# A change to a kernel

A Trainium2 kernel in raw Bass. Each change is traced through the code before it is run; then its result is given, and at the end why.

## The inputs

From the reference program:

~~~python
D_MODEL = 2048
BATCH = 1
SEQ = 256
DEPTH = 1
MIX_WIDTH = D_MODEL
ATTN_WIDTH = MIX_WIDTH // 2
SSM_WIDTH = MIX_WIDTH - ATTN_WIDTH
ATTN_HEAD_DIM = 128
ATTN_HEADS = ATTN_WIDTH // ATTN_HEAD_DIM
MOBA_BLOCK = 256
MOBA_TOPK = 3
Q_CHUNK = 32
SSM_HEAD_DIM = 64
SSM_HEADS = SSM_WIDTH // SSM_HEAD_DIM
SSM_GROUPS = 2
SSM_HEADS_PER_GROUP = SSM_HEADS // SSM_GROUPS
SSM_STATE = 128
SSM_CONV = 4
SSD_CHUNK = 128
XBC_WIDTH = SSM_WIDTH + 2 * SSM_GROUPS * SSM_STATE
IN_COLS = 3 * ATTN_WIDTH + SSM_WIDTH + XBC_WIDTH + SSM_HEADS
SPLIT_POINTS = (ATTN_WIDTH, 2 * ATTN_WIDTH, 3 * ATTN_WIDTH,
                3 * ATTN_WIDTH + SSM_WIDTH, 3 * ATTN_WIDTH + SSM_WIDTH + XBC_WIDTH)
D_FF = 5632
FFN_CONV = 3
EPS = 1e-6
ATTN_WIDTH_2 = D_MODEL // 2
HEAD_DIM_ATTN = 128
N_HEADS_ATTN = ATTN_WIDTH_2 // HEAD_DIM_ATTN
DILATION_PATTERNS = ((128, 1), (512, 4), (2048, 16))
RET_WIDTH = D_MODEL // 2
N_HEADS_RET = 4
RET_V_DIM = RET_WIDTH // N_HEADS_RET
RET_CHUNK = 128
def setup_inputs(seed=0):
    out = dict(first_inputs(seed))
    for name, value in second_inputs(seed + 1).items():
        if name != "x":
            out[name + "_2"] = value
    return out
def setup_inputs(seed=0):
    import zlib
    import numpy as np
    out = dict(_drawn_inputs(seed))
    spreads = {}
    factors = {'norm1_w': 2.876,
     'q_norm_w': 8.0,
     'k_norm_w': 8.0,
     'ssm_conv_b': 3.1,
     'ssm_norm_w': 4.646,
     'norm2_w': 4.511,
     'ffn_conv_b': 4.483,
     'norm_gain_2': 8.0,
     'b_ada_2': 4.977,
     'ret_decay_logit_f_2': 21.984,
     'final_gain_2': 23.03,
     'ret_decay_logit_b_2': 26.032}
    for name, (base, spread) in spreads.items():
        noise = np.random.default_rng([zlib.crc32(name.encode()), seed]).standard_normal(out[name].shape)
        drawn = base * np.exp(spread * noise) if base else spread * noise
        out[name] = __import__('jax').numpy.asarray(drawn.astype(out[name].dtype))
    for name, factor in factors.items():
        out[name] = (out[name] * factor).astype(out[name].dtype)
    return out
~~~

## The kernel

This version passes the check below. Parts that the changes do not touch are left out, as marked.

~~~python
from contextlib import ExitStack
import concourse.bass as bass
from concourse import mybir
F32 = mybir.dt.float32
F32R = mybir.dt.float32r
ALU = mybir.AluOpType
ACT = mybir.ActivationFunctionType
AX_X = mybir.AxisListType.X
P = 128
S = 256
D = 2048
DT = D // P
# ... lines 13 to 16 left out
FF_TILES = 44
FF_GROUPS = FF_TILES // 4
# ... lines 19 to 21 left out
LEAD = 4
B_IN, B_OUT, B_FF = 0, 11, 15
B_IN2 = B_FF + 3 * FF_GROUPS
B_OUT2 = B_IN2 + 14
BLOCKS = B_OUT2 + 4
G_IN, G_OUT, G_FF = 0, 11, 15
G_IN2 = G_FF + 6 * FF_GROUPS
G_OUT2 = G_IN2 + 14
# ... lines 30 to 49 left out
def build(nc, xT, weights, w_dt, w_ada, c_rows, params, const1, const2, outT):
    ctx = ExitStack()
    with ctx:
        at = [(nc.sbuf_base + 127) // 128 * 128]
        def place(name, shape, dtype=F32, offset=None):
# ... lines 55 to 57 left out
            if offset is None:
# ... lines 59 to 64 left out
        X, _ = place("X", [P, DT, S])
# ... lines 66 to 101 left out
        SQY = [buf[:, :, :, :].rearrange("p a b s -> p (a b) s") for buf in (PTS1, SB1)]
# ... lines 103 to 105 left out
        CG, o = place("CG", [P, 4, S], offset=o)
# ... lines 107 to 109 left out
        SQX2, o = place("SQX2", [P, 2, 4, S], offset=o)
        ah2, o = place("ah2", [P, 4, S], F32R, offset=o)
        al2, o = place("al2", [P, 4, S], F32R, offset=o)
        TH, _ = place("TH", [P, 8, S], offset=area)
        QB, o = place("QB", [P, 56, S], offset=ada_at)
        c2, o = place("c2", [P, 6, 2, S], offset=o)
        DM, o = place("DM", [P, RET_HEADS, 2, S], offset=o)
        SB2, o = place("SB2", [P, 2, 2, S], offset=o)
        PTS2, o = place("PTS2", [P, 2, 2, S], offset=o)
        VS2, o = place("VS2", [P, 2, 2, P], offset=o)
        assert o <= nc.sbuf_usable_end, (o, nc.sbuf_usable_end)
        E12 = SB2
        SQR = c2[:, 2:4, :, :]
        SQX4, _ = place("SQX4", [P, 2, 4, S], offset=ada_at)
        PS = ctx.enter_context(nc.psum_tensor("PS", [P, 8, 512], F32))
        def col(name, i=0, n=1):
# ... lines 126 to 133 stand in the diff
        def acc_tiles(par):
            return PS[:, 2 * par:2 * par + 2, :].rearrange("p b (t s) -> p (b t) s", t=2)
        s_prm, s_cst, s_x = sem("s_prm"), sem("s_cst"), [sem(f"s_x{c}") for c in range(len(X_PARTS))]
        s_raw = [sem(f"s_raw{j}") for j in range(RAW)]
        s_hi = sem("s_hi")
        s_lo = sem("s_lo")
        s_used = sem("s_used")
        s_warm = sem("s_warm")
        s_evac = sem("s_evac")
        s_gh, s_gl = sem("s_gh"), sem("s_gl")
        s_mask, s_wdt, s_c2, s_out = sem("s_mask"), sem("s_wdt"), sem("s_c2"), sem("s_out")
        s_ready = sem("s_ready")
        s_sq, s_sum, s_ss, s_root, s_rb = (sem("s_sq"), sem("s_sum"), sem("s_ss"), sem("s_root"), sem("s_rb"))
        s_dve, s_act = sem("s_dve"), sem("s_act")
        s_base, s_tap, s_silu = sem("s_base"), sem("s_tap"), sem("s_silu")
        s_fbase, s_ftap, s_fsilu, s_prod, s_ah, s_al = (sem("s_fbase"), sem("s_ftap"), sem("s_fsilu"),
                                                       sem("s_prod"), sem("s_ah"), sem("s_al"))
# ... lines 151 to 169 left out
        s_fold, s_own, s_near, s_far = sem("s_fold"), sem("s_own"), sem("s_near"), sem("s_far")
# ... lines 171 to 174 left out
        def _(sp):
            for j in range(RAW):
                if j < len(X_PARTS):
                    part = slice(*X_PARTS[j])
                    sp.dma_start(X[:, part, :], xT[:, part, :]).then_inc(s_x[j], 16)
# ... lines 180 to 185 left out
            for q, signal, count in ((1, s_fin, 1), (2, s_fin, 2), (0, s_pool, 1), (3, s_fin, 4)):
                sp.wait_ge(signal, count)
                sp.dma_start(outT[:, 4 * q:4 * q + 4, :], X[:, 4 * q:4 * q + 4, :]).then_inc(s_out, 16)
            sp.wait_ge(s_out, 64)
        @block.gpsimd
        def _(pool):
# ... lines 192 to 203 left out
            x = X[:, 0:4, :]
            pool.tensor_tensor(x, x, rb[:, :].unsqueeze(1).to_broadcast([P, 4, S]), ALU.mult).then_inc(s_pool, 1)
        @block.scalar
        def _(act):
            links = [0]
            def link(ins):
                links[0] += 1
                ins.then_inc(s_act, 1)
                act.wait_ge(s_act, links[0])
            def split(blk, j):
                blk, j = blk + j // RAW, j % RAW
                act.wait_ge(s_raw[j], blk * 16 + 16)
                act.wait_ge(s_used, blk * RAW + j + 1)
                act.activation(whi[:, j % SPLIT, :], raw[:, j, :], ACT.Copy).then_inc(s_hi, 1)
            def group(blk):
                for j in range(8):
                    split(blk, LEAD + j)
            def squares(k, c, buf):
                if c >= 2:
                    act.wait_ge(s_sum, SUMS[k] + c - 1)
                if c < 3 or k < 2:
                    act.activation(buf[:, (c > 0) * 1, :, :], X[:, 4 * c:4 * c + 4, :], ACT.Square).then_inc(s_sq, 1)
# ... lines 226 to 232 stand in the diff
                        gained(12 + t, SQUARES[k] + 4 + t)
            def gained(t, squared):
                act.wait_ge(s_sq, squared)
                act.activation(X[:, t, :], X[:, t, :], ACT.Copy, scale=col("final", t)).then_inc(s_gain, 1)
            def root(k, n):
                act.wait_ge(s_ss, k + 1)
                act.activation(rb[:, :], PS[:, 4, 0:S], ACT.Sqrt, bias=col("eps"), scale=1.0 / n).then_inc(s_root, 1)
            def column_root(k):
                act.wait_ge(s_ss, k + 1)
                act.activation(rcol[:, k - 2, :], PS[:, 2 * late_par[k - 2], 0:2], ACT.Sqrt, bias=col("eps"),
                               scale=1.0 / D).then_inc(s_rcol, 1)
            def scaled_hi(name, first, end):
                for t in range(first, end):
                    act.activation(gh[:, t, :], X[:, t, :], ACT.Copy, scale=col(name, t)).then_inc(s_gh, 1)
# ... lines 247 to 250 left out
            for u in range(DT // 2):
# ... lines 252 to 254 left out
                for t in (2 * u, 2 * u + 1):
                    act.activation(gh[:, t, :], X[:, t, :], ACT.Copy, scale=col("norm1", t)).then_inc(s_gh, 1)
                if u < 4:
                    split(B_IN, u)
# ... lines 259 to 273 left out
            def gate_silu(buf, at, evac, signal):
                act.wait_ge(s_evac, evac)
                act.activation(buf[:, at:at + 4, :], buf[:, at:at + 4, :], ACT.Silu).then_inc(signal, 1)
            def head_squares(h):
# ... lines 278 to 283 left out
                act.activation(PTS1[:, h % 2, :, :], QKVZ[:, q:q + 5:4, :], ACT.Square).then_inc(s_nsq, 1)
# ... lines 285 to 319 left out
                    act.activation(gh[:, 8 + h, :], QB[:, ZA2 + h, :], ACT.Copy).then_inc(s_ahi, 1)
            def attention_slot(n, b, h0, layer):
                for h in range(h0, h0 + 4):
                    step = n - (b + 2 * (h - h0))
                    if 0 <= step < 6:
                        attention(step, h, layer)
            def converted(k, buf, a, b):
                src = a + 2 * k if k < 4 else b + 2 * (k - 4)
                act.activation(gh[:, 2 * k:2 * k + 2, :], buf[:, src:src + 2, :], ACT.Copy).then_inc(s_gh, 1)
            def slot1(n):
                if n < 4:
                    squares(0, n, SQX1)
# ... lines 332 to 338 stand in the diff
                    if j < 4:
                        ssm_base(g, j)
                    if j == 6:
                        ssm_silu(g)
                if n == 10:
                    act.wait_ge(s_sp, 1)
                    act.activation(DTW[:, 2, :], DTW[:, 1, :], ACT.Exp, scale=-1.0).then_inc(s_spe, 1)
                    act.activation(small[:, 168:169], col("a_log"), ACT.Exp).then_inc(s_spe, 1)
# ... lines 347 to 353 stand in the diff
                    act.wait_ge(s_crow, 16)
                    act.activation(c_act[:, :], c_act[:, :], ACT.Silu).then_inc(s_c, 1)
                if n == 33:
                    gate_silu(QKVZ, Z, G_IN + 4 + 2, s_z)
                if n == 41:
                    gate_silu(QKVZ, Z + 4, G_IN + 5 + 2, s_z)
                if 35 <= n < 35 + SSM_HEADS:
                    h = n - 35
                    act.wait_ge(s_e, 3 * h + 3)
                    act.activation(EM[:, h % 3, :, :], EM[:, h % 3, :, :], ACT.Exp).then_inc(s_ex, 1)
                for g in range(2):
                    if n == 53 + g:
                        act.wait_ge(s_yo, 16)
                        act.activation(SQY[g], QKVZ[:, Z + 4 * g:Z + 4 * g + 4, :], ACT.Square).then_inc(s_ysq, 1)
# ... lines 368 to 382 left out
            for n in range(IN_SLOTS):
                split(B_IN, LEAD + n)
                slot1(n)
            for s in range(32):
                split(B_OUT, LEAD + s)
                slot1(IN_SLOTS + s)
                if s in (13, 15, 23, 31):
                    c = (13, 15, 23, 31).index(s)
                    act.wait_ge(s_evac, G_OUT + c + 3)
                    squares(1, c, SQX2)
# ... lines 393 to 395 left out
            def ffn_base(i, val):
                src, dst = (UV, CV) if val else (UG, CG)
                for t in range(4):
                    k = (i * 4 + t + (FF_TILES if val else 0)) * 4 + AT["ffn_conv"]
                    act.activation(dst[:, t, :], src[:, t, 2:2 + S], ACT.Identity, bias=prm[:, bass.ds(k, 1)],
                                   scale=prm[:, bass.ds(k + 3, 1)]).then_inc(s_fbase, 1)
            def ffn_silu(i):
                act.wait_ge(s_ftap, i * 16 + 8)
                act.activation(CG[:, :, :], CG[:, :, :], ACT.Silu).then_inc(s_fsilu, 1)
            def ffn_hi(i, hi=ah):
                act.wait_ge(s_prod, i + 1)
                act.activation(hi[:, :, :], CG[:, :, :], ACT.Copy).then_inc(s_ah, 1)
            group(B_FF)
            root(1, D)
            split(B_FF + 1, LEAD)
            act.wait_ge(s_evac, G_FF + 1 + 2)
            ffn_base(0, False)
            for j in range(1, 8):
                split(B_FF + 1, LEAD + j)
            act.wait_ge(s_evac, G_FF + 2 + 2)
            ffn_base(0, True)
            def ffn(i):
                blk = i * 3 + (B_FF - 1)
                grp = i * 6 + (G_FF - 4)
                split(blk, LEAD)
                ffn_silu(i - 1)
                for j in range(1, 4):
                    split(blk, LEAD + j)
                ffn_hi(i - 1)
                for j in range(4, 8):
                    split(blk, LEAD + j)
                split(blk + 1, LEAD)
                act.wait_ge(s_evac, grp + 3)
                ffn_base(i, False)
                for j in range(1, 8):
                    split(blk + 1, LEAD + j)
                split(blk + 2, LEAD)
                act.wait_ge(s_evac, grp + 4)
# ... lines 434 to 442 stand in the diff
                ffn(i)
            ffn(last)
            for d in range(4):
                if d < 3:
                    split(B_IN2 - 1, LEAD + 2 * d)
                    split(B_IN2 - 1, LEAD + 2 * d + 1)
                    act.wait_ge(s_evac, G_IN2 - 4 + d + 3)
                squares(2, d, SQX2)
            column_root(2)
            for t in range(DT):
                act.wait_ge(s_h, t + 1)
                act.activation(gh[:, t, :], TH[:, t % 8, :], ACT.Identity, bias=modT[:, t:t + 1]).then_inc(s_gh, 1)
                if t in TURNS:
                    split(B_IN2 - 1, LEAD + 6 + TURNS.index(t))
            act.dma_start(c2[:, :, :, :], const2).then_inc(s_c2, 16)
            def slot2(n):
                if n in (16, 17):
                    gate_silu(QB, ZA2 + 4 * (n - 16), G_IN2 + 2 + 2, s_zs)
                if n in (32, 33):
                    gate_silu(QB, ZR2 + 4 * (n - 32), G_IN2 + 4 + 2, s_zs)
# ... lines 463 to 471 left out
                for r in range(RET_HEADS):
# ... lines 473 to 479 left out
                    if step == 3:
# ... lines 481 to 483 left out
                        act.activation(SQR[:, r % 2, :, :], QB[:, VR2 + 2 * r:VR2 + 2 * r + 2, :], ACT.Square
# ... lines 485 to 495 left out
            for n in range(IN2_SLOTS):
                if n >= len(TURNS) - 2:
                    split(B_IN2, LEAD + n)
                if n % 8 == 7:
                    g = n // 8
                    act.wait_ge(s_used, 8 * B_IN2 + n + 1 + SPLIT)
                    act.activation(QB[:, 4 * g:4 * g + 4, :], acc_tiles((G_IN2 + g) % 2), ACT.Copy).then_inc(s_evac, 1)
                slot2(n)
            for s in range(32):
                if s < 28:
                    split(B_OUT2, LEAD + s)
                slot2(IN2_SLOTS + s)
                if s in (13, 15, 23, 31):
# ... lines 509 to 511 left out
                    squares(3, c, SQX4)
                    if c < 3:
                        for t in range(4 * c, 4 * c + 4):
                            gained(t, SQUARES[3] + c + 1)
# ... lines 516 to 519 left out
        def _(dve):
            links = [0]
            def link(ins):
                links[0] += 1
                ins.then_inc(s_dve, 1)
                dve.wait_ge(s_dve, links[0])
            def split(blk, j):
                blk, j = blk + j // RAW, j % RAW
                dve.wait_ge(s_hi, blk * RAW + j + 1)
                dve.tensor_tensor(wlo[:, j % SPLIT, :], raw[:, j, :], whi[:, j % SPLIT, :].bitcast(F32),
                                  ALU.subtract).then_inc(s_lo, 1)
            def group(blk):
                for j in range(8):
                    split(blk, LEAD + j)
            def finished(last, grp):
                dve.wait_ge(s_used, last + 1 + SPLIT)
                dve.wait_ge(s_evac, grp + 2)
            def add_to_x(last, grp, par, first):
                finished(last, grp)
                x = X[:, first:first + 4, :]
                dve.tensor_tensor(x, acc_tiles(par), x, ALU.add).then_inc(s_evac, 1)
            def scaled_lo(base, name, first, end):
                for t in range(first, end):
                    dve.wait_ge(s_gh, base + t + 1)
                    dve.scalar_tensor_tensor(gl[:, t, :], X[:, t, :], col(name, t), gh[:, t, :].bitcast(F32),
                                             ALU.mult, ALU.subtract).then_inc(s_gl, 1)
            def sum_chunk(k, c, buf):
                dve.wait_ge(s_sq, SQUARES[k] + c + 1)
                if c > 1:
                    dve.wait_ge(s_sum, SUMS[k] + c - 1)
                dve.tensor_tensor(buf[:, 0, :, :], buf[:, 0, :, :], buf[:, 1, :, :], ALU.add).then_inc(s_sum, 1)
            def fold(k, c, buf):
# ... lines 552 to 561 stand in the diff
                dve.wait_ge(s_spread, k - 1)
            def inverse_root(k):
                dve.wait_ge(s_root, k + 1)
                dve.reciprocal(rb[:, :], rb[:, :]).then_inc(s_rb, 1)
            dve.sem_inc(s_evac, 2)
            dve.wait_ge(s_prm, 16)
            for u in range(DT // 2):
                for t in (2 * u, 2 * u + 1):
                    dve.wait_ge(s_gh, t + 1)
                    dve.scalar_tensor_tensor(gl[:, t, :], X[:, t, :], col("norm1", t), gh[:, t, :].bitcast(F32),
                                             ALU.mult, ALU.subtract).then_inc(s_gl, 1)
                if u < 4:
                    split(B_IN, u)
# ... lines 575 to 580 left out
            def ssm_taps(g, t):
                w = 5 * (4 * g + t)
                dve.wait_ge(s_base, 4 * g + t + 1)
                for k in range(3):
                    if k:
                        dve.wait_ge(s_tap, 12 * g + 3 * t + k)
                    dve.scalar_tensor_tensor(conv_acc[:, t, :], U[:, 4 * g + t, 2 - k:2 - k + S],
                                             col("ssm_conv", w + 3 - k), conv_acc[:, t, :], ALU.mult, ALU.add
# ... lines 589 to 594 left out
            def dt_steps(n):
                if n == 10:
                    dve.wait_ge(s_dtp, 1)
                    link(dve.tensor_tensor(W[0][:, 0:S], PS[:, 5, 0:S], rb[:, :], ALU.mult))
                    dve.tensor_scalar(W[0][:, 0:S], W[0][:, 0:S], col("dt_bias"), None, ALU.add)
                    link(dve.tensor_copy(W[0][:, S:], col("decay", 0, 8)))
                    dve.scalar_tensor_tensor(W[1], W[0], -1.0, W[0], ALU.mult, ALU.max).then_inc(s_sp, 1)
                if n == 11:
                    dve.wait_ge(s_spe, 1)
                    dve.tensor_scalar(W[3], W[2], 1.0, None, ALU.add).then_inc(s_sp, 1)
                    dve.wait_ge(s_sp, 2)
                    link(dve.tensor_scalar(W[1], W[3], 1.0, None, ALU.is_equal))
                if n == 12:
                    link(dve.scalar_tensor_tensor(W[5], W[3], -1.0, W[1], ALU.add, ALU.add))
                    link(dve.reciprocal(W[5], W[5]))
                if n == 13:
                    dve.wait_ge(s_spl, 1)
                    link(dve.tensor_tensor(W[4], W[4], W[1], ALU.add))
                    link(dve.tensor_tensor(W[4], W[4], W[5], ALU.mult))
                if n == 14:
                    link(dve.tensor_tensor(W[4], W[4], W[2], ALU.mult))
                    link(dve.scalar_tensor_tensor(small[:, 248:256], W[0][:, S:], 0.0, W[4][:, S:], ALU.min, ALU.subtract))
                    link(dve.scalar_tensor_tensor(W[1][:, 0:S], W[0][:, 0:S], 0.0, W[4][:, 0:S], ALU.max, ALU.add))
# ... lines 618 to 624 stand in the diff
            NB = small[:, 176:224].rearrange("p (k h) -> p k h", k=3)
            def bias_steps():
                dve.wait_ge(s_ac, 1)
                dve.wait_ge(s_at, 1)
                dve.tensor_scalar(NB[:, 0, :], PS[:, 7, 0:16], -1.0, None, ALU.mult)
                link(dve.tensor_scalar(NB[:, 2, :], PS[:, 7, 16:32], -1.0, None, ALU.mult))
                dve.tensor_tensor(NB[:, 1, :], PS[:, 7, 32:48], NB[:, 0, :], ALU.add).then_inc(s_nb, 1)
            def spread_x(j):
                dve.wait_ge(s_xt, j + 1)
                if j == 0:
                    dve.wait_ge(s_dts, 2)
                for c in range(2):
# ... lines 637 to 646 left out
            def decay(h):
# ... lines 648 to 652 left out
                for k in range(3):
                    lo = P if k else 0
                    dve.tensor_scalar(EM[:, h % 3, k, :], PS[:, 4 + h % 2, lo:lo + P], NB[:, k, h:h + 1], 0.0,
                                      ALU.add, ALU.min).then_inc(s_e, 1)
# ... lines 657 to 661 left out
            def ssm_out(j):
# ... lines 663 to 666 left out
                dve.scalar_tensor_tensor(YB[:, j % 2, :], U[:, j, 3:3 + S], col("d_skip", j), PS[:, 6 + j % 2, 0:S],
                                         ALU.mult, ALU.add).then_inc(s_yo, 1)
                dve.wait_ge(s_yo, 2 * j + 1)
                dve.tensor_tensor(QKVZ[:, Z + j, :], YB[:, j % 2, :], QKVZ[:, Z + j, :], ALU.mult).then_inc(s_yo, 1)
            def ssm_norm(g):
                dve.wait_ge(s_yrt, g + 1)
                link(dve.reciprocal(YB[:, g, :], YB[:, g, :]))
# ... lines 674 to 677 left out
            def head_norm(h):
                dve.wait_ge(s_nrt, h + 1)
                link(dve.reciprocal(SB1[:, h % 2, :, :], SB1[:, h % 2, :, :]))
# ... lines 681 to 684 left out
            def attention(step, h, layer):
                H = layer * HEADS + h
                SB = SB2 if layer else SB1
                if step == 0:
                    if layer:
                        if h >= 2:
                            dve.wait_ge(s_pt, H - 1)
                        link(dve.scalar_tensor_tensor(SB[:, h % 2, :, :], c2[:, 0, :, :], -2.0 ** -(h + 1),
                                                      c2[:, 1, :, :], ALU.mult, ALU.add))
# ... lines 694 to 698 left out
                    dve.scalar_tensor_tensor(SB[:, h % 2, :, :], PS[:, 4, :].rearrange("p (c d) -> p c d", c=2),
                                             SCALE, SB[:, h % 2, :, :] if layer else mask[:, :, :],
                                             ALU.mult, ALU.add).then_inc(s_sb, 1)
# ... lines 702 to 704 left out
                if step == 1:
                    k = 2 * (h % 2)
                    dve.wait_ge(s_exp, 2 * H + 2)
                    link(dve.reciprocal(small[:, 8 + k:10 + k], small[:, 4 + k:6 + k]))
# ... lines 709 to 728 left out
            def converted(k, before, buf, a, b):
                src = a + 2 * k if k < 4 else b + 2 * (k - 4)
                dve.wait_ge(s_gh, before + k + 1)
                dve.tensor_tensor(gl[:, 2 * k:2 * k + 2, :], buf[:, src:src + 2, :], gh[:, 2 * k:2 * k + 2, :].bitcast(F32),
                                  ALU.subtract).then_inc(s_gl, 1)
            def slot1(n):
                if 1 <= n < 4:
                    sum_chunk(0, n, SQX1)
                if n == 3:
                    fold(0, 3, SQX1)
                if n == 5:
                    dve.wait_ge(s_wdth, 1)
                    dve.tensor_tensor(wdt_l[:, :], wdt_f[:, :], wdt_h[:, :].bitcast(F32), ALU.subtract).then_inc(s_wdtl, 1)
                if n == 6:
                    inverse_root(0)
                    dve.wait_ge(s_rb, 1)
                    dve.wait_ge(s_ready, 1)
                g, j = n // 8 - 1, n % 8
# ... lines 747 to 753 stand in the diff
                if n in (32, 33):
                    masked(n - 32)
                if 34 <= n < 34 + SSM_HEADS:
                    decay(n - 34)
                if 35 <= n < 35 + SSM_HEADS:
                    weigh(n - 35)
                if 38 <= n < 54 and n % 2 == 0:
                    ssm_out((n - 38) // 2)
                if n in (56, 57):
                    ssm_norm(n - 56)
                if n in (60, 62, 64, 66):
                    head_norm((n - 60) // 2)
# ... lines 766 to 772 left out
            for n in range(IN_SLOTS):
                split(B_IN, LEAD + n)
# ... lines 775 to 782 left out
            for s in range(32):
                split(B_OUT, LEAD + s)
                slot1(IN_SLOTS + s)
                if s in (13, 15, 23, 31):
                    c = (13, 15, 23, 31).index(s)
                    add_to_x(8 * B_OUT + s, G_OUT + c, (G_OUT + c) % 2, 4 * c)
                    if 0 < c < 3:
                        sum_chunk(1, c, SQX2)
# ... lines 791 to 795 left out
            def ffn_evac(last, grp, par, dst):
                finished(last, grp)
                dve.tensor_tensor(dst[:, :, 2:2 + S], acc_tiles(par), rb[:, :].unsqueeze(1).to_broadcast([P, 4, S]),
                                  ALU.mult).then_inc(s_evac, 1)
            def ffn_taps(i, val, t):
                src, dst = (UV, CV) if val else (UG, CG)
                k = (i * 4 + t + (FF_TILES if val else 0)) * 4 + AT["ffn_conv"]
                n = 4 if val else 0
                dve.wait_ge(s_fbase, i * 8 + (n + t + 1))
                dve.scalar_tensor_tensor(dst[:, t, :], src[:, t, 1:1 + S], prm[:, bass.ds(k + 2, 1)], dst[:, t, :],
                                         ALU.mult, ALU.add).then_inc(s_ftap, 1)
                dve.wait_ge(s_ftap, i * 16 + (2 * (n + t) + 1))
                dve.scalar_tensor_tensor(dst[:, t, :], src[:, t, 0:S], prm[:, bass.ds(k + 1, 1)], dst[:, t, :],
                                         ALU.mult, ALU.add).then_inc(s_ftap, 1)
            def ffn_product(i):
                dve.wait_ge(s_fsilu, i + 1)
                dve.wait_ge(s_ftap, i * 16 + 16)
                dve.tensor_tensor(CG[:, :, :], CG[:, :, :], CV[:, :, :], ALU.mult).then_inc(s_prod, 1)
            def ffn_lo(i, hi=ah, lo=al):
                dve.wait_ge(s_ah, i + 1)
                dve.tensor_tensor(lo[:, :, :], CG[:, :, :], hi[:, :, :].bitcast(F32), ALU.subtract).then_inc(s_al, 1)
            for j in range(8):
                split(B_FF, LEAD + j)
                if j == 1:
                    sum_chunk(1, 3, SQX2)
                    fold(1, 3, SQX2)
# ... lines 822 to 825 left out
            split(B_FF + 1, LEAD)
            for j in range(1, 8):
                split(B_FF + 1, LEAD + j)
                if 2 <= j < 6:
                    ffn_taps(0, False, j - 2)
            ffn_evac(8 * B_FF + 15, G_FF + 1, (G_FF + 1) % 2, UV)
            for t in range(4):
                ffn_taps(0, True, t)
            last = FF_GROUPS - 1
# ... lines 835 to 839 left out
            def ffn(i, ada=False):
# ... lines 841 to 843 left out
                for j in range(8):
                    split(blk, LEAD + j)
                    if j == 1:
                        ffn_product(i - 1)
                    if j == 5:
                        ffn_lo(i - 1)
                    if ada and j in (0, 3, 6):
                        ada_tile(i, j // 3)
                ffn_evac(unit + 7, grp, G_FF % 2, UG)
                for j in range(8):
                    split(blk + 1, LEAD + j)
                    if 2 <= j < 6:
                        ffn_taps(i, False, j - 2)
                    if ada and j in (0, 6, 7):
                        ada_tile(i, 3 + (0, 6, 7).index(j))
# ... lines 859 to 871 stand in the diff
                ffn(i, True)
            for i in range(1 + ADA_TILES // ADA_STEP, FF_GROUPS):
                ffn(i)
            dve.wait_ge(s_ada, ADA_TILES)
# ... lines 876 to 896 stand in the diff
            column_inverse(2)
            for t in range(DT + 1):
                if t < DT:
                    if t >= 8:
                        dve.wait_ge(s_gl, 2 * DT + 10 + t - 7)
                    dve.scalar_tensor_tensor(TH[:, t % 8, :], X[:, t, :], modT[:, 16 + t:17 + t], spread(2),
                                             ALU.mult, ALU.mult).then_inc(s_h, 1)
                if t:
                    k = t - 1
                    dve.wait_ge(s_gh, 2 * DT + 6 + k + 1)
                    dve.scalar_tensor_tensor(gl[:, k, :], TH[:, k % 8, :], modT[:, k:k + 1], gh[:, k, :].bitcast(F32),
                                             ALU.add, ALU.subtract).then_inc(s_gl, 1)
                    if k in TURNS:
                        split(B_IN2 - 1, LEAD + 6 + TURNS.index(k))
            def decays(r):
# ... lines 912 to 918 left out
                dve.tensor_tensor(DM[:, r, :, :], E12[:, 0, :, :], E12[:, 1, :, :], ALU.add).then_inc(s_dm, 1)
# ... lines 920 to 931 left out
            def gated(r):
                dve.wait_ge(s_rrt, r + 1)
                link(dve.reciprocal(VS2[:, r % 2, :, :], VS2[:, r % 2, :, :]))
# ... lines 935 to 955 left out
            for n in range(IN2_SLOTS):
                if n >= len(TURNS) - 2:
                    split(B_IN2, LEAD + n)
                slot2(n)
            for s in range(32):
                if s < 28:
                    split(B_OUT2, LEAD + s)
                slot2(IN2_SLOTS + s)
                if s in (13, 15, 23, 31):
                    c = (13, 15, 23, 31).index(s)
                    if c == 3:
                        fold(3, 2, SQX4)
                    else:
                        finished(8 * B_OUT2 + s, G_OUT2 + c)
                    for t in range(4):
                        k = 4 * c + t
                        acc = acc_tiles((G_OUT2 + c) % 2)
                        if c == 3:
                            acc = own
                            if t < 3:
                                dve.wait_ge(s_own, 3 + t + 1)
                            else:
                                finished(8 * B_OUT2 + s, G_OUT2 + c)
# ... lines 979 to 985 stand in the diff
                    if 0 < c < 3:
                        sum_chunk(3, c, SQX4)
            column_inverse(3)
            dve.wait_ge(s_gain, 15)
            for first, tiles in ((4, 4), (8, 4), (12, 3)):
                x = X[:, first:first + tiles, :]
                dve.tensor_tensor(x, x, spread(3).unsqueeze(1).to_broadcast([P, tiles, S]), ALU.mult).then_inc(s_fin, 1)
            dve.scalar_tensor_tensor(X[:, 15, :], X[:, 15, :], col("final", 15), spread(3), ALU.mult, ALU.mult
                                     ).then_inc(s_fin, 1)
        @block.tensor
        def _(pe):
            def product(b, out, tiles, first, last, hi, lo, apart=False, ready=None):
                for half in range(2):
                    kt = tiles[half]
                    if ready is not None:
                        pe.wait_ge(s_gl, ready(kt))
                    for t in range(4):
                        w = slice(512 * half + P * t, 512 * half + P * t + P)
                        pe.matmul(out[:, t, :], whi[:, b, w], hi[:, kt, :], start=first and half == 0 and (apart or t % 2 == 0),
                                  stop=False, skip_group_check=True)
                        pe.matmul(out[:, t, :], whi[:, b, w], lo[:, kt, :], start=False, stop=False,
                                  skip_group_check=True)
                        mm = pe.matmul(out[:, t, :], wlo[:, b, w], hi[:, kt, :], start=False, stop=last and half == 1,
                                       skip_group_check=True)
                mm.then_inc(s_used, 1)
            def group(unit, j0, units, grp, par, hi, lo, need):
                pe.wait_ge(s_evac, grp + 1)
                for u in range(units):
                    pe.wait_ge(s_lo, unit + (u + 1))
                    if need is not None:
                        pe.wait_ge(s_gl, need(2 * u + 1))
                    product((j0 + u) % SPLIT, acc_tiles(par), (2 * u, 2 * u + 1), u == 0, u == units - 1, hi, lo)
            def last_pair(b, kts, first, unit, hi, lo):
                for t in range(4):
                    for u in range(2):
                        if t == 0:
                            pe.wait_ge(s_lo, unit + u + 1)
                        for half in range(2):
                            kt = kts[2 * u + half]
                            w = slice(512 * half + P * t, 512 * half + P * t + P)
                            pe.matmul(own[:, t, :], whi[:, b + u, w], hi[:, kt, :], start=first and u == 0 and half == 0,
                                      stop=False, skip_group_check=True)
                            pe.matmul(own[:, t, :], whi[:, b + u, w], lo[:, kt, :], start=False, stop=False,
                                      skip_group_check=True)
                            mm = pe.matmul(own[:, t, :], wlo[:, b + u, w], hi[:, kt, :], start=False,
                                           stop=(u == 1 and half == 1), skip_group_check=True)
                        if t == 3:
                            mm.then_inc(s_used, 1)
                    if t < 3:
                        mm.then_inc(s_own, 1)
# ... lines 1036 to 1047 stand in the diff
                    for c in range(2):
                        mm = pe.matmul(out[:, P * c:P * c + P], rcol[:, k - 2, c:c + 1].to_broadcast([P, P]), ident,
                                       start=(c == 0), stop=(c == 1), skip_group_check=True)
                    mm.then_inc(s_spread, 1)
            def whole(blk, grp, par, need):
                group(blk * 8, 0, 8, grp, par, gh, gl, need)
            def stream_in(blk, grp, n, need):
                g, u = n // 8, n % 8
                if u == 0:
                    pe.wait_ge(s_evac, grp + g + 1)
                pe.wait_ge(s_lo, 8 * blk + n + 1)
                product(n % SPLIT, acc_tiles((grp + g) % 2), (2 * u, 2 * u + 1), u == 0, u == 7, gh, gl,
                        ready=need if g == 0 else None)
            def stream_out(blk, grp, s, base, last=False):
# ... lines 1062 to 1066 left out
                product(s % SPLIT, own if last else acc_tiles((grp + g) % 2), (2 * u, 2 * u + 1), u == 0,
                        u == 7 and not last, gh, gl, apart=last)
            def sum_squares(k, buf):
                pe.wait_ge(s_fold, k + 1)
                if k:
                    pe.wait_ge(s_root, k)
                pe.matmul(PS[:, 4, 0:S], ones, buf[:, 0, 0, :], start=True, stop=True).then_inc(s_ss, 1)
            pe.sem_inc(s_used, SPLIT)
            def attention(step, h, layer):
# ... lines 1076 to 1081 left out
                if step == 0:
                    if layer:
                        pe.wait_ge(s_evac, (G_IN2 + 10 if h < 4 else G_IN2 + 13) + 2)
# ... lines 1085 to 1091 left out
                if step == 3:
                    if layer:
                        pe.wait_ge(s_evac, (G_IN2 + 11 if h < 4 else G_OUT2) + 2)
# ... lines 1095 to 1114 left out
                    if layer and h:
                        pe.wait_ge(s_gated, h)
                    if not layer and h:
                        pe.wait_ge(s_ahi, h)
                        if h > 4:
                            pe.wait_ge(s_gl, DT + 6 + h - 4)
                    for b in range(2):
                        mm = pe.matmul(PS[:, 6, 0:S], VS[:, h % 2, b, :], PTS[:, h % 2, b, :],
                                       start=(b == 0), stop=(b == 1))
                    mm.then_inc(s_pv, 1)
            def attention_slot(n, b, h0, layer):
                for h in range(h0, h0 + 4):
                    step = n - (b + 2 * (h - h0))
# ... lines 1128 to 1134 stand in the diff
                    pe.wait_ge(s_wdtl, 1)
                    for kt in range(DT):
                        w = slice(16 * kt, 16 * kt + P)
                        pe.matmul(PS[:, 5, 0:S], wdt_h[:, w], gh[:, kt, :], start=(kt == 0), stop=False)
# ... lines 1139 to 1152 stand in the diff
                    pe.matmul(PS[:, 7, 32:48], ones, LA[:, 0, :], start=True, stop=True)
                    for c in range(2):
                        mm = pe.matmul(PS[0:16, 7, S + P * c:S + P * c + P], LA[:, c, :], tri, start=True, stop=True)
                    mm.then_inc(s_ac, 1)
                if 24 <= n < 32:
                    j = n - 24
                    pe.wait_ge(s_silu, 2)
                    if j >= 2:
                        pe.wait_ge(s_xd, 2 * j - 2)
                    for c in range(2):
                        mm = pe.transpose(PS[:, 4 + j % 2, P * c:P * c + P], U[:, j, 3 + P * c:3 + P * c + P], ident)
                    mm.then_inc(s_xt, 1)
# ... lines 1165 to 1180 left out
                if 37 <= n < 37 + SSM_HEADS:
# ... lines 1182 to 1186 left out
                    pe.matmul(PS[lo:lo + 64, bank, 0:S], XD[:, 0, 64 * q:64 * q + 64], EM[:, q % 3, 0:2, :],
                              start=True, stop=False, skip_group_check=True)
                    pe.matmul(PS[lo:lo + 64, bank, P:S], XD[:, 1, 64 * q:64 * q + 64], EM[:, q % 3, 2, :],
                              start=False, stop=True, skip_group_check=True).then_inc(s_y, 1)
# ... lines 1191 to 1220 left out
            sum_squares(1, SQX2)
            whole(B_FF + 1, G_FF + 1, (G_FF + 1) % 2, need_ff)
            def down(i, unit, grp, hi=ah, lo=al):
                pe.wait_ge(s_al, i + 1)
                for d in range(4 if hi is ah else 3):
                    group(unit + 2 * d, 2 * d, 2, grp + d, (G_FF + d) % 2, hi, lo, None)
            with pe.Fori(1, FF_GROUPS) as i:
# ... lines 1228 to 1230 left out
            down(FF_GROUPS - 1, 8 * (B_IN2 - 1), G_IN2 - 4, ah2, al2)
            last_pair(2, range(4), True, 8 * B_IN2 - 2, ah2, al2)
            column_squares(2, SQX2)
            def slot2(n):
                for r in range(RET_HEADS):
                    step = n - (RET0 + 2 * r)
                    if step == 0:
                        pe.wait_ge(s_evac, G_IN2 + 8 + 2)
# ... lines 1239 to 1270 left out
            for n in range(IN2_SLOTS):
                stream_in(B_IN2, G_IN2, n, lambda kt: before + kt + 1)
                slot2(n)
            for s in range(30):
                stream_out(B_OUT2, G_OUT2, s, before + DT, last=OUT_UNITS[s][0] == 3)
                slot2(IN2_SLOTS + s)
            last_pair(2, range(12, 16), False, 8 * B_OUT2 + 30, gh, gl)
            column_squares(3, SQX4)
# ... lines 1279 to 1286 left out
def kernel(**inputs):
# ... lines 1288 to 1297 left out
    for i in range(FF_GROUPS + 1):
        if i < FF_GROUPS:
            parts += [gates[i], gates[FF_GROUPS + i]]
# ... lines 1301 to 1344 left out
~~~

## The check

Each version is built for the chip and then run in the instruction-level simulator with its race detector on. The run must end, and the outputs must be finite and agree with the reference within bounds. A version can fail by a data race, a semaphore race, a deadlock, NaN or inf, wrong values, a read of memory that it has not written, or a refusal by the build. The simulator fills memory that was never written with NaN and refuses most reads of bytes that still belong to an earlier tile.

## Change 1, to the kernel above

~~~diff
--- before.py
+++ after.py
@@ -126,8 +126,10 @@
             return prm[:, AT[name] + i:AT[name] + i + n]
         own = PS[:, 4:8, 0:S]
         rcol = small[:, 228:232].rearrange("p (k c) -> p k c", k=2)
-        SQUARES, SUMS = (0, 4, 8, 15), (0, 3, 6, 8)
+        SQUARES, SUMS = (0, 4, 8, 15), (0, 3, 6, 7)
         late_par = ((G_IN2 - 1) % 2, (G_OUT2 + 3) % 2)
+        def near_tile(k, t):
+            return CG[:, t, :] if k == 2 else SQX4[:, 1, t, :]
         TURNS = (3, 5, 7, 9, 11, 13, 15)
         def spread(k):
             return PS[:, 2 * late_par[k - 2] + 1, 0:S]
@@ -226,7 +228,7 @@
                     return
                 for t in range(4):
                     act.wait_ge(s_tile, 4 * (k - 2) + t + 1)
-                    act.activation(buf[:, 1, t, :], X[:, 12 + t, :], ACT.Square).then_inc(s_sq, 1)
+                    act.activation(near_tile(k, t), X[:, 12 + t, :], ACT.Square).then_inc(s_sq, 1)
                     if t == 0:
                         act.activation(small[:, 241:242], col("eps"), ACT.Sqrt).then_inc(s_warm, 1)
                     if k == 3 and t < 3:
@@ -332,7 +334,7 @@
                 if n == 4:
                     act.wait_ge(s_wdt, 16)
                     act.activation(wdt_h[:, :], wdt_f[:, :], ACT.Copy).then_inc(s_wdth, 1)
-                if n == 5:
+                if n == 6:
                     root(0, D)
                 g, j = n // 8 - 1, n % 8
                 if 0 <= g < 3:
@@ -347,7 +349,7 @@
                 if n == 11:
                     act.wait_ge(s_sp, 2)
                     act.activation(DTW[:, 4, :], DTW[:, 3, :], ACT.Ln).then_inc(s_spl, 1)
-                if n == 19:
+                if n == 20:
                     act.wait_ge(s_ac, 1)
                     act.activation(small[0:16, 256:512], PS[0:16, 7, S:2 * S], ACT.Copy).then_inc(s_at, 1)
                 if n == 32:
@@ -434,9 +436,9 @@
                 ffn_base(i, True)
                 for j in range(1, 8):
                     split(blk + 2, LEAD + j)
-                    if i is last and j == 4:
+                    if i is last and j == 2:
                         ffn_silu(i)
-                    if i is last and j == 7:
+                    if i is last and j == 5:
                         ffn_hi(i, ah2)
             last = FF_GROUPS - 1
             with act.Fori(1, last) as i:
@@ -552,10 +554,11 @@
                 dve.wait_ge(s_sum, SUMS[k] + c)
                 link(dve.tensor_tensor(buf[:, 0, 0:2, :], buf[:, 0, 0:2, :], buf[:, 0, 2:4, :], ALU.add))
                 dve.tensor_tensor(buf[:, 0, 0, :], buf[:, 0, 0, :], buf[:, 0, 1, :], ALU.add).then_inc(s_fold, 1)
-            def near(k, t, buf):
+            def near(k, t, buf, count):
                 dve.wait_ge(s_sq, SQUARES[k] + 4 + t)
-                dve.wait_ge(s_near if t else s_fold, 2 * (k - 2) + 1 if t else k + 1)
-                dve.tensor_tensor(buf[:, 0, 0, :], buf[:, 0, 0, :], buf[:, 1, t, :], ALU.add).then_inc(s_near, 1)
+                dve.wait_ge(s_near, count)
+                dve.wait_ge(s_fold, k + 1)
+                dve.tensor_tensor(buf[:, 0, 0, :], buf[:, 0, 0, :], near_tile(k, t), ALU.add).then_inc(s_near, 1)
             def column_inverse(k):
                 dve.wait_ge(s_rcol, k - 1)
                 dve.reciprocal(rcol[:, k - 2, :], rcol[:, k - 2, :]).then_inc(s_icol, 1)
@@ -618,7 +621,7 @@
                 if n == 15:
                     dve.wait_ge(s_spe, 2)
                     dve.tensor_scalar(W[3][:, 0:S], W[1][:, 0:S], small[:, 168:169], -1.0, ALU.mult, ALU.mult).then_inc(s_la, 1)
-                if n == 17:
+                if n == 18:
                     dve.wait_ge(s_dtr, 1)
                     dve.tensor_copy(small[:, 16:48], PS[:, 5, 0:32]).then_inc(s_dts, 1)
                     dve.tensor_copy(small[:, 88:120], PS[:, 5, 32:64]).then_inc(s_dts, 1)
@@ -747,7 +750,7 @@
                 if 0 <= g < 3 and 1 <= j < 5:
                     ssm_taps(g, j - 1)
                 dt_steps(n)
-                if n == 20:
+                if n == 21:
                     bias_steps()
                 if 24 <= n < 32:
                     spread_x(n - 24)
@@ -859,13 +862,14 @@
                 ffn_evac(unit + 15, grp + 1, (G_FF + 1) % 2, UV)
                 for j in range(8):
                     split(blk + 2, LEAD + j)
-                    if i is last and j == 7:
+                    if i is last and j == 6:
                         ffn_lo(i, ah2, al2)
                     if j % 2:
                         add_to_x(unit + (16 + j), grp + (2 + j // 2), (G_FF + j // 2) % 2, 4 * (j // 2))
-                    if 2 <= j < 6:
-                        ffn_taps(i, True, j - 2)
-                    if i is last and j == 6:
+                    first = 0 if i is last else 2
+                    if first <= j < first + 4:
+                        ffn_taps(i, True, j - first)
+                    if i is last and j == 4:
                         ffn_product(i)
             dve.wait_ge(s_c, 1)
             with dve.Fori(1, 1 + ADA_TILES // ADA_STEP) as i:
@@ -876,21 +880,31 @@
             link(dve.tensor_tensor(modT[:, :], modT[:, :], col("b_ada", 0, 48), ALU.add))
             dve.scalar_tensor_tensor(modT[:, 16:32], modT[:, 16:32], 1.0, col("gain2", 0, 16), ALU.add, ALU.mult
                                      ).then_inc(s_mt, 1)
-            for d in range(3):
-                split(B_IN2 - 1, LEAD + 2 * d)
-                split(B_IN2 - 1, LEAD + 2 * d + 1)
-                add_to_x(8 * (B_IN2 - 1) + 2 * d + 1, G_IN2 - 4 + d, (G_IN2 - 4 + d) % 2, 4 * d)
-                if d:
-                    sum_chunk(2, d, SQX2)
-            fold(2, 2, SQX2)
-            for t in range(4):
+            def last_add(t):
                 if t < 3:
                     dve.wait_ge(s_own, t + 1)
                 else:
                     finished(8 * B_IN2 - 1, G_IN2 - 1)
                 dve.tensor_tensor(X[:, 12 + t, :], own[:, t, :], X[:, 12 + t, :], ALU.add).then_inc(s_tile, 1)
-                if t in (1, 2):
-                    near(2, t - 1, SQX2)
+            for d in range(2):
+                split(B_IN2 - 1, LEAD + 2 * d)
+                split(B_IN2 - 1, LEAD + 2 * d + 1)
+                add_to_x(8 * (B_IN2 - 1) + 2 * d + 1, G_IN2 - 4 + d, (G_IN2 - 4 + d) % 2, 4 * d)
+            sum_chunk(2, 1, SQX2)
+            fold(2, 1, SQX2)
+            add_to_x(8 * (B_IN2 - 1) + 5, G_IN2 - 2, (G_IN2 - 2) % 2, 8)
+            last_add(0)
+            split(B_IN2 - 1, LEAD + 4)
+            last_add(1)
+            dve.wait_ge(s_sq, SQUARES[2] + 3)
+            link(dve.tensor_tensor(SQX2[:, 1, 0:2, :], SQX2[:, 1, 0:2, :], SQX2[:, 1, 2:4, :], ALU.add))
+            link(dve.tensor_tensor(SQX2[:, 1, 0, :], SQX2[:, 1, 0, :], SQX2[:, 1, 1, :], ALU.add))
+            last_add(2)
+            dve.wait_ge(s_fold, 3)
+            dve.tensor_tensor(SQX2[:, 0, 0, :], SQX2[:, 0, 0, :], SQX2[:, 1, 0, :], ALU.add).then_inc(s_near, 1)
+            near(2, 0, SQX2, 1)
+            last_add(3)
+            split(B_IN2 - 1, LEAD + 5)
             dve.wait_ge(s_tile, 4)
             dve.sem_inc(s_evac, 1)
             dve.wait_ge(s_mt, 1)
@@ -979,7 +993,7 @@
                         dve.scalar_tensor_tensor(X[:, k, :], acc[:, t, :], modT[:, 32 + k:33 + k], X[:, k, :], ALU.mult,
                                                  ALU.add).then_inc(s_tile if c == 3 else s_part, 1)
                         if c == 3 and t in (1, 2):
-                            near(3, t - 1, SQX4)
+                            near(3, t - 1, SQX4, 1 + t)
                     if c < 3:
                         dve.wait_ge(s_part, 4 * c + 4)
                         dve.sem_inc(s_evac, 1)
@@ -1036,12 +1050,13 @@
             def column_squares(k, buf):
                 at = PS[:, 2 * late_par[k - 2], 0:2]
                 pe.wait_ge(s_near, 2 * (k - 1))
-                for n, src in enumerate((buf[:, 0, 0, :], buf[:, 1, 2, :], buf[:, 1, 3, :])):
+                tiles = range(1, 4) if k == 2 else range(2, 4)
+                for n, src in enumerate([buf[:, 0, 0, :]] + [near_tile(k, t) for t in tiles]):
                     if n:
-                        pe.wait_ge(s_sq, SQUARES[k] + 5 + n)
+                        pe.wait_ge(s_sq, SQUARES[k] + 4 + tiles[n - 1])
                     for c in range(2):
                         mm = pe.matmul(at[:, c:c + 1], src[:, P * c:P * c + P], ones[:, 0:1], start=(n == 0 and c == 0),
-                                       stop=(n == 2), skip_group_check=True)
+                                       stop=(n == len(tiles)), skip_group_check=True)
                 mm.then_inc(s_ss, 1)
                 pe.wait_ge(s_icol, k - 1)
                 for out in (spread(k), own[:, 0, :])[0:k - 1]:
@@ -1128,7 +1143,7 @@
                     if 0 <= step < 6:
                         attention(step, h, layer)
             def slot1(n):
-                if n == 5:
+                if n == 6:
                     pe.wait_ge(s_cst, 16)
                     sum_squares(0, SQX1)
                 if n == 9:
@@ -1139,14 +1154,14 @@
                         pe.matmul(PS[:, 5, 0:S], wdt_h[:, w], gl[:, kt, :], start=False, stop=False)
                         mm = pe.matmul(PS[:, 5, 0:S], wdt_l[:, w], gh[:, kt, :], start=False, stop=(kt == DT - 1))
                     mm.then_inc(s_dtp, 1)
-                if n == 17:
+                if n == 18:
                     pe.wait_ge(s_la, 1)
                     for k, src in enumerate((W1, W3)):
                         for c in range(2):
                             mm = pe.transpose(PS[:, 5, 32 * k + 16 * c:32 * k + 16 * c + 16], src[0:16, P * c:P * c + P],
                                               ident[0:16, 0:16])
                     mm.then_inc(s_dtr, 1)
-                if n == 19:
+                if n == 20:
                     pe.wait_ge(s_dts, 2)
                     for c in range(2):
                         pe.matmul(PS[:, 7, 16 * c:16 * c + 16], tri, LA[:, c, :], start=True, stop=True)
~~~

### Trace

1. The hunks in order.
 - SUMS[3] goes from 8 to 7. `near_tile(k, t)` is new: `CG[:, t, :]` for k=2, `SQX4[:, 1, t, :]` for k=3.
 - ScalarE `squares`: the per-tile squares go to `near_tile`.
 - ScalarE slot1: root moves from n=5 to 6, and the `s_at` copy from 19 to 20.
 - ScalarE last FFN group: `ffn_silu` moves from j=4 to 2, `ffn_hi` from 7 to 5.
 - VectorE `near` takes a `count` and waits on both `s_near` and `s_fold`.
 - VectorE slot1: the `s_dtr` copies move from 17 to 18, `bias_steps` from 20 to 21.
 - VectorE last FFN group: value taps at j=0..3, product at 4, `ffn_lo` at 6.
 - VectorE end of the FFN: chunk 2 is no longer given to `sum_chunk`; it is folded inside `SQX2[:, 1]`. The adds and splits are reordered.
 - VectorE late layer: `near(3, t - 1, SQX4, 1 + t)`.
 - TensorE `column_squares`: three direct tiles for k=2, two for k=3.
 - TensorE slot1: 5 to 6, 17 to 18, 19 to 20.

2. SUMS and the count of `s_sum`. Its printed increment is in `sum_chunk`.
 - k=0: slot1 `if 1 <= n < 4` gives c=1,2,3, so the value is 3.
 - k=1: `if 0 < c < 3` gives c=1,2, and `sum_chunk(1, 3, SQX2)` in the B_FF group gives the third, so 6.
 - k=2 after the change: only `sum_chunk(2, 1, SQX2)`, so 7.
 - k=3: `if 0 < c < 3` gives c=1,2, starting from 7.
 The constants (0, 3, 6, 7) agree with these counts as group starts. `fold(2, 1)` waits for 6+1=7, which is met. `fold(3, 2)` waits for 9, which follows two sums.

3. Readers of SUMS[2] on ScalarE. `squares` opens with `if c >= 2:` and `act.wait_ge(s_sum, SUMS[k] + c - 1)`, before any test of c=3 or of k. ScalarE runs `for d in range(4): ... squares(2, d, SQX2)`.
 - d=0 and d=1: no wait; `s_sq` goes to 9, then 10 (SQUARES[2] is 8).
 - d=2: wait for 6+1=7, met by `sum_chunk(2, 1)`. The square overwrites `buf[:, 1]` after the sum read it; `s_sq` is 11.
 - d=3: wait for 6+2=8. The activation is skipped for k=2, and the tile loop follows this wait.
 Before the change `sum_chunk` for d=1 and d=2 raised the semaphore to 8. Who raises it to 8 now?

4. VectorE after the change, in program order.
 - d=0, 1: splits and adds; then `sum_chunk(2, 1)` with `s_sq` ≥ 10 raises `s_sum` to 7. `fold(2, 1)` raises `s_fold` to 3.
 - `add_to_x(...+5, ...)` adds the third quarter, which lets ScalarE do squares d=2.
 - `last_add(0)`, the split at LEAD+4 and `last_add(1)` raise `s_tile` through two tiles.
 - `dve.wait_ge(s_sq, SQUARES[2] + 3)` asks for 11, met. The two folds in `SQX2[:, 1]` use `link`, which increments `s_dve`, not `s_sum`.
 - `last_add(2)`, then the combining add, which increments `s_near` to 1.
 - `near(2, 0, SQX2, 1)`: `dve.wait_ge(s_sq, SQUARES[k] + 4 + t)` asks for 12.
 The twelfth `s_sq` increment is the square of tile 12 into `CG[:, 0, :]`. ScalarE issues it only after its d=3 wait for `s_sum` ≥ 8.

5. Closing the loop. The next printed `s_sum` increment on VectorE is `sum_chunk(3, 1, SQX4)` in the output phase, far behind `near(2, 0)` in the same program. ScalarE waits for VectorE's eighth sum and VectorE waits for ScalarE's twelfth square. Could left-out lines add to `s_sum`? The old `fold(2, 2)` waited for exactly 8, with two printed k=2 sums on top of 6, so SUMS leaves no room for a hidden one; none of the changed lines adds one. TensorE also stops, in `column_squares(2)`, at `pe.wait_ge(s_near, 2)` with `s_near` at 1. The cycle does not depend on timing.

6. Is anything stuck or raced earlier? Slot moves first. At n=6 TensorE runs `sum_squares(0)` after unit 6, ScalarE runs `root`, VectorE `inverse_root`. Unit 6 was split LEAD=4 slots ahead, so no engine needs a later slot of another; the accumulator copy at n=7 comes after `rb`. The chain 18, 20, 20, 21 keeps producer before consumer: `s_dtr`, `s_dts`, `s_ac`, `s_at`, `s_nb`. Bank 5 is reused by the transposes of n=24 and later, after the copies at 18. These close.

7. Last FFN group. VectorE at j=0..3 does value taps, needing `s_fbase` from `ffn_base(i, True)`, which ScalarE issues after split LEAD of blk+2. Product at j=4 needs `s_fsilu`; ScalarE issues silu after split LEAD+2. `ffn_hi` after LEAD+5 needs the product. VectorE's split at j=5 needs only the hi half already issued ahead of `ffn_hi`. `ffn_lo` at j=6 needs `s_ah`. No cycle here.

8. The splits at LEAD+4 and LEAD+5 of block B_IN2-1 belong to units 0 and 1 of the next block. Their hi halves are issued on ScalarE under d=2, before the squares. Third add needs units 4 and 5 only, split under d=0; `last_pair` needs units 6 and 7, split under d=1. VectorE therefore does reach `near(2, 0)`.

9. New operand `CG` as square target: its last FFN readers are `ffn_hi` and `ffn_lo`, both ahead of `last_add(0)`, whose `s_tile` the square waits on. The k=2 matmul reads of tiles 1..3 wait for `s_sq` 13, 14, 15, matching increments 13 to 15. All are SBUF float32 operands. No fault, though these lines are never reached for k=2.

10. Weighing. One certain fault stands: `squares(2, 3)` still waits for `s_sum` 8 while only 7 sums occur before VectorE blocks on ScalarE's next square. Nothing earlier fails on the printed lines. The forecast is a deadlock at the end of the FFN, on every schedule.

Verdict before the run: it deadlocks (chance of passing: 3 in 100).

### Result

The version deadlocked.

~~~text
DeadlockException: Deadlock detected!
simulate(): machine quiescent with 40 timeline(s) still parked — deadlock:
  Core 0: DVE waits for ACT, ACT waits for DVE.
  The program has branches, so an instruction said to be still to come may never run.
  Core 0: DVE is stuck at I-3710 (EventSemaphore, just before kernel.py:561): s_sq (Sem127) is 11 and must be >= 12. ACT I-1400 (Activation, kernel.py:231) would add 1, but comes 1 instruction 
~~~

## Trying a fix

Steps 3 to 5 found this fault. The message's `s_sq` 11 against 12 is `near(2, 0)` lacking the square at kernel.py:231, which step 3's wait for `s_sum` 8 holds back. `near_tile` now sends k=2 tiles to `CG`, so that wait guards nothing; k=3 needs its wait.

~~~diff
--- before.py
+++ after.py
@@ -222,5 +222,5 @@
                     split(blk, LEAD + j)
             def squares(k, c, buf):
-                if c >= 2:
+                if c >= 2 and (k, c) != (2, 3):
                     act.wait_ge(s_sum, SUMS[k] + c - 1)
                 if c < 3 or k < 2:
~~~

The tile squares of k=2 now wait only for `s_tile`, so `s_sq` reaches 12 and `near(2, 0)` raises `s_near` to 2. The square writes `CG`, whose last VectorE read precedes `last_add(0)`. For k=3 the waits stay 8 and 9, met by its two sums, and `s_near` runs 2, 3, 4. The remaining risk is in code never reached before: an overlap of `CG` in the left-out placements, or another ordering gap. Chance of passing: 87 in 100.

The patched version passed the check.

The run confirms that the version with the k=2, c=3 wait dropped ends with right values and no reported race; it was not run on a chip. The patch cures the fault and adds no order: the tile squares of k=2 keep their `s_tile` waits, and k=3 keeps its waits for 8 and 9. That "k=3 needs its wait" was too strong for c=3: VectorE raises `s_tile` for those tiles only after `fold(3, 2)` has waited for `s_sum` 9, so the `s_tile` waits already order the squares after that sum. The wait for 9 is met and does no harm; the wait for 8, at c=2, keeps the square off the half that `sum_chunk(3, 1, SQX4)` reads. It gives up no part of the change. The run tested all the hunks together, so it proves none of them alone.

## Why change 1 failed

A wait for at least a count can end only if enough increments can come without the waiting engine's own later work. Here `act.wait_ge(s_sum, SUMS[k] + c - 1)` stands ahead of the branch that skips the c=3 activation, so it binds k=2 as well. Before the change `sum_chunk(2, 2, SQX2)` met it.

The rule comes from the code and the message. A chip would hang too: the debugging page of the Trainium skill lists unsatisfiable semaphore waits as a cause of hangs.

The trace in hindsight. Steps 3 to 5 decided it, and the message bears them out. Step 8 holds too: with LEAD=4, LEAD+0 and LEAD+1 are units 4 and 5 of the block, split under d=0, and LEAD+4 and LEAD+5 are the first two units of B_IN2, split on ScalarE under d=2 before the squares. Step 9 holds on the order of `CG`, which the passing run of the patched version agrees with. Step 5's exclusion of hidden increments rested on the old count; the result settles it. The slot moves in `slot1` come before this point, and the message reports nothing against them; the k=3 changes come after it, were not reached by the failing version, and passed with the patched version.

To carry over. When a change removes a semaphore increment, recompute every wait on that semaphore, on every engine, including a wait placed ahead of a branch that skips the work it once guarded.
